# A change to a kernel

A Trainium2 kernel in raw Bass. Each change is traced through the code before it is run; then its result is given, and at the end why.

## The inputs

From the reference program:

~~~python
D_MODEL = 1024
BATCH = 1
SEQ = 1024
DEPTH = 2
DEC_BATCH = 1
DEC_SEQ = 32
PAST_LEN = 256
CHUNK = 64
N_MIXERS = 2
N_GDN_LAYERS = (DEPTH + 1) // 2
N_MLSTM_LAYERS = DEPTH // 2
GDN_HEADS = 8
GDN_DK = 128
GDN_DV = 128
GDN_KW = GDN_HEADS * GDN_DK
GDN_VW = GDN_HEADS * GDN_DV
GDN_QKV = 2 * GDN_KW + GDN_VW
GDN_IN = GDN_QKV + GDN_VW + 2 * GDN_HEADS
CONV_W = 4
DT_MIN = 1e-3
DT_MAX = 0.1
ML_HEADS = 8
ML_DK = 64
ML_DV = 128
ML_KW = ML_HEADS * ML_DK
ML_VW = ML_HEADS * ML_DV
ML_IN = 2 * ML_KW + 2 * ML_VW + 2 * ML_HEADS
FFN_HIDDEN = ((-(-8 * D_MODEL // 3)) + 255) // 256 * 256
RMS_EPS = 1e-6
L2_EPS = 1e-6
NEG = -1e30
kernel_name = "hybrid_gdn_mlstm_streaming_step"
_drawn_inputs = setup_inputs
def setup_inputs(seed: int = 0) -> dict:
    key = jax.random.key(seed)
    ks = jax.random.split(key, 24)
    f32 = jnp.float32
    NG, NM = N_GDN_LAYERS, N_MLSTM_LAYERS
    def nrm(k, shape, s):
        return s * jax.random.normal(k, shape, f32)
    dt = jnp.exp(jax.random.uniform(ks[10], (NG, GDN_HEADS), f32, math.log(DT_MIN), math.log(DT_MAX)))
    return {
        "x_prompt": nrm(ks[0], (BATCH, SEQ, D_MODEL), 1.0),
        "x_sample": nrm(ks[1], (DEC_BATCH, DEC_SEQ, D_MODEL), 1.0),
        "state_gdn_conv": nrm(ks[2], (NG, DEC_BATCH, CONV_W - 1, GDN_QKV), 1.0),
        "state_gdn_S": nrm(ks[3], (NG, DEC_BATCH, GDN_HEADS, GDN_DK, GDN_DV), 0.1),
        "state_mlstm_C": nrm(ks[4], (NM, DEC_BATCH, ML_HEADS, ML_DK, ML_DV), 0.3),
        "state_mlstm_n": nrm(ks[5], (NM, DEC_BATCH, ML_HEADS, ML_DK), 0.3),
        "state_mlstm_m": nrm(ks[6], (NM, DEC_BATCH, ML_HEADS), 1.0),
        "norm_mix": 1.0 + nrm(ks[7], (DEPTH, D_MODEL), 0.01),
        "gdn_w_in": nrm(ks[8], (NG, D_MODEL, GDN_IN), D_MODEL ** -0.5),
        "gdn_conv_w": nrm(ks[9], (NG, CONV_W, GDN_QKV), CONV_W ** -0.5),
        "gdn_a_log": jnp.log(jax.random.uniform(ks[11], (NG, GDN_HEADS), f32, 1.0, 16.0)),
        "gdn_dt_bias": dt + jnp.log(-jnp.expm1(-dt)),
        "gdn_norm": 1.0 + nrm(ks[12], (NG, GDN_DV), 0.01),
        "gdn_w_out": nrm(ks[13], (NG, GDN_VW, D_MODEL), GDN_VW ** -0.5),
        "ml_w_in": nrm(ks[14], (NM, D_MODEL, ML_IN), D_MODEL ** -0.5),
        "ml_b_i": nrm(ks[15], (NM, ML_HEADS), 0.1),
        "ml_b_f": 3.0 + nrm(ks[16], (NM, ML_HEADS), 0.5),
        "ml_norm": 1.0 + nrm(ks[17], (NM, ML_VW), 0.01),
        "ml_w_out": nrm(ks[18], (NM, ML_VW, D_MODEL), ML_VW ** -0.5),
        "norm_ffn": 1.0 + nrm(ks[19], (DEPTH, D_MODEL), 0.01),
        "ffn_w_gu": nrm(ks[20], (DEPTH, D_MODEL, 2 * FFN_HIDDEN), D_MODEL ** -0.5),
        "ffn_w_down": nrm(ks[21], (DEPTH, FFN_HIDDEN, D_MODEL), FFN_HIDDEN ** -0.5),
        "norm_final": 1.0 + nrm(ks[22], (D_MODEL,), 0.01),
    }
def setup_inputs(seed=0):
    import zlib
    import numpy as np
    out = dict(_drawn_inputs(seed))
    spreads = {}
    factors = {'gdn_norm': 5.902, 'ml_norm': 8.0, 'norm_ffn': 4.747, 'norm_final': 5.652}
    for name, (base, spread) in spreads.items():
        noise = np.random.default_rng([zlib.crc32(name.encode()), seed]).standard_normal(out[name].shape)
        drawn = base * np.exp(spread * noise) if base else spread * noise
        out[name] = __import__('jax').numpy.asarray(drawn.astype(out[name].dtype))
    for name, factor in factors.items():
        out[name] = (out[name] * factor).astype(out[name].dtype)
    return out
~~~

## The kernel

This version passes the check below. Parts that the changes do not touch are left out, as marked.

~~~python
import math
from contextlib import ExitStack
import concourse.bass as bass
from concourse import mybir
ALU = mybir.AluOpType
ACT = mybir.ActivationFunctionType
AX = mybir.AxisListType
F32 = mybir.dt.float32
F32R = mybir.dt.float32r
BF16 = mybir.dt.bfloat16
P = 128
PROMPT = 1024
SAMPLE = 32
TOK = PROMPT + SAMPLE
D = 1024
KB = D // P
NU = 3
UNIT = TOK // NU
HEADS = 8
DK, DV = 128, 128
# ... lines 21 to 23 left out
TILES = 9
BATCHES = 3
# ... lines 26 to 28 left out
CW = GCOL + SAMPLE
CPAD = GCOL + P
CU = CW // NU
LEVELS = 7
RMS_EPS = 1e-6
# ... lines 34 to 38 left out
def unit_cols(n):
    return slice(n * UNIT, (n + 1) * UNIT)
# ... lines 41 to 53 left out
def split_product(pe, out, w_hi, w_lo, rhs_hi, rhs_lo, first, last):
    pe.matmul(out, w_hi, rhs_hi, start=first, stop=False)
    pe.matmul(out, w_hi, rhs_lo, start=False, stop=False)
    return pe.matmul(out, w_lo, rhs_hi, start=False, stop=last)
# ... lines 58 to 60 left out
    def __init__(self, nc, tk, ctx, sem, name, ring, stages=2):
# ... lines 62 to 64 left out
        self.hi = buf("hi", [P, ring, KB, P], F32R)
        self.lo = buf("lo", [P, ring, KB, P], F32R)
# ... lines 67 to 94 left out
    B = 6
    U = 4 * NU + NU * KB
    ps, x = tk.ps, tk.x
# ... lines 98 to 100 left out
        ws = WeightStream(nc, tk, ctx, sem, tag, B)
# ... lines 102 to 196 left out
def norm_phase(nc, tk, gain, tag, spill, first=None):
    ps, x = tk.ps, tk.x
    H = KB // 2
    BY_POOL = 5
    with ExitStack() as ctx:
# ... lines 202 to 204 left out
        sq = buf("sq", [P, 2, KB, UNIT], F32)
# ... lines 206 to 208 left out
        sq_done, ss_done, ln_done, r_done = sem("sq_done"), sem("ss_done"), sem("ln_done"), sem("r_done")
# ... lines 210 to 254 left out
        def _(dve):
            def low(n):
                dve.wait_ge(hi_done, n + 1)
                cols = unit_cols(n)
# ... lines 259 to 276 left out
        def _(pool):
            if first:
                first[1](pool)
            for n in range(NU):
                pool.wait_ge(hi_done, n + 1)
                cols = unit_cols(n)
# ... lines 283 to 286 left out
    ps, x = tk.ps, tk.x
# ... lines 288 to 353 left out
def store_phase(nc, tk, gain, y_prompt, y_sample):
    ps, x = tk.ps, tk.x
    with ExitStack() as ctx:
# ... lines 357 to 359 left out
        sq = buf("sq", [P, KB, UNIT], F32)
        r = buf("r", [P, TOK], F32)
        rows = buf("rows", [P, 2, D], F32)
        g_in, sq_done, ss_done, ln_done, r_done, y_done = (
# ... lines 364 to 371 left out
        def _(sp):
            sp.dma_start(g[:], gain.rearrange("(k p) -> p k", p=P), allow_slow_non_contiguous=True).then_inc(g_in, 16)
            for c in range(TILES):
                sp.wait_ge(copied, 2 * (c + 1))
                dst = y_prompt[0, c * P:(c + 1) * P] if c < TILES - 1 else y_sample[0]
# ... lines 377 to 397 left out
        def _(act):
            nc.scalar.preload_act_table_set("natural_log_exp_and_others")
            for n in range(NU):
# ... lines 401 to 404 left out
                nc.scalar.activation(r[:, unit_cols(n)], ps[:, 4 + n, 0:UNIT], ACT.Ln, bias=tk.eps[:, 0:1],
                                     scale=1.0 / D).then_inc(ln_done, 1)
# ... lines 407 to 425 left out
def out_phase(nc, tk, w_out, tag):
    ps, x = tk.ps, tk.x
    with ExitStack() as ctx:
        sem = semaphores(nc, ctx, tag)
        buf = lambda s, *a: ctx.enter_context(nc.sbuf_tensor(f"{tag}_{s}", *a))
        ws = WeightStream(nc, tk, ctx, sem, tag, 2)
# ... lines 432 to 478 left out
        def _(dve):
            for k in range(KB):
                dve.wait_ge(hi_done, k + 1)
                nc.vector.tensor_tensor(tk.lo[:, k], x[:, k], tk.hi[:, k].bitcast(F32),
                                        ALU.subtract).then_inc(lo_done, 1)
            dve.wait_ge(x_in, 16)
            with dve.Fori(0, KB // 2) as t:
                for b in range(2):
                    for n in range(NU):
                        dve.wait_ge(unit_done, t * 6 + (6 + 3 * b + n + 1))
                        cols = x[:, bass.ds(t * 2 + b, 1), unit_cols(n)].rearrange("p a t -> p (a t)")
                        nc.vector.tensor_tensor(cols, cols, ps[:, 3 * b + n, 0:UNIT],
                                                ALU.add).then_inc(added, 1)
def gdn_phase(nc, tk, a):
    ps = tk.ps
    B = 4
    U = B * NU
# ... lines 496 to 503 stand in the diff
            taps[divmod(start + tap, LEVELS)] = (ch, tap)
    SUMS = ((0, 1), (2, 3), (), (4,), (5,), (), ())
# ... lines 506 to 511 stand in the diff
        buf = lambda s, *a: ctx.enter_context(nc.sbuf_tensor(f"gdn_{s}", *a))
        ws = WeightStream(nc, tk, ctx, sem, "gdn", 2)
# ... lines 514 to 518 left out
        R = HIST * 3 * HEADS
        tails_turned, tails_copied, tails_out = sem("tails_turned"), sem("tails_copied"), sem("tails_out")
        gain = buf("gain", [P, 1], F32)
# ... lines 522 to 526 left out
        hg = buf("head_gates", [P, NQ + 1, TILES], F32)
        sq = buf("sq", [P, 2, CU], F32)
        rs = buf("rs", [P, 2, CU], F32)
        gam = buf("gam", [P, BATCHES, P], F32)
        exp_d = buf("exp_d", [P, BATCHES, P], F32)
        mt = buf("mt", [P, BATCHES, P], F32)
        mt_l = buf("mt_level", [P, 2, BATCHES, P], F32)
        wz = buf("wz", [P, BATCHES, P], F32)
        z = buf("z", [P, 2, 2, BATCHES, P], F32)
        att = buf("att", [P, 2, BATCHES, P], F32)
        qd = buf("qd", [P, 2, BATCHES, P], F32)
        k_tail = buf("k_tail", [P, 2, BATCHES, P], F32)
        v_tok = buf("v_tok", [P, 2, BATCHES, P], F32)
# ... lines 540 to 545 stand in the diff
                                                         sem("z_silu_done"))
        taps_taken, frames_taken, cols_taken = sem("taps_taken"), sem("frames_taken"), sem("cols_taken")
        sq_done, ss_done, ln_done, rs_done, unit_len = (sem("sq_done"), sem("ss_done"), sem("ln_done"),
                                                        sem("rs_done"), sem("unit_len_done"))
        osq_done, oss_done, oln_done, ors_done = sem("osq_done"), sem("oss_done"), sem("oln_done"), sem("ors_done")
        prep_done, expd_done, e_done, gam_done = sem("prep_done"), sem("expd_done"), sem("e_done"), sem("gam_done")
        made = sem("att_mt_qd_done")
        tok_done = sem("tok_done")
        level_masked, z_first, z_done = sem("level_masked"), sem("z_first_done"), sem("z_done")
        wz_done, wz_copied, pz_done = sem("wz_done"), sem("wz_copied"), sem("pz_done")
        chain, y_done, vn_done, o_done, s_done = (sem("chain"), sem("y_done"), sem("vn_done"), sem("o_done"),
                                                  sem("s_done"))
        s_in, s_out, s_init = sem("state_landed"), sem("state_stored"), sem("state_zeroed")
        o_normed, final_done = sem("o_normed"), sem("final_done")
        block = ctx.enter_context(nc.Block())
        @block.sync
        def _(sp):
            def weights(t, ahead, b):
                ws.load(sp, t * B + (ahead * B + b), b % 2, w_in[:, :, bass.ds(t * P + (ahead * P + b * D), P)])
# ... lines 565 to 595 left out
        def _(pool):
# ... lines 597 to 603 left out
            def mask(t, r, l):
                i = r * LEVELS + l
                pool.wait_ge(made, t * 9 + 3 * r + 3)
                if r > 0 or l >= 2:
                    pool.wait_ge(wz_done, t * 21 + (i - 1))
                nc.gpsimd.tensor_tensor(mt_l[:, i % 2], mt[:],
                                        tk.joins[:, l][:, None, :].to_broadcast([P, BATCHES, P]),
                                        ALU.mult).then_inc(level_masked, 1)
            def head(t, ahead):
                for r in range(BATCHES):
                    for l in range(LEVELS):
                        mask(t, r, l)
                        for first, k, b in ((2, 1, 1), (LEVELS + 1, 1, 2), (2 * LEVELS, 1, 3), (2 * LEVELS + 4, 2, 0)):
                            half = r * LEVELS + l - first
                            if half in (0, 1) and ahead >= k:
                                weights(t, k, b, (half,))
            for b in range(B):
# ... lines 621 to 623 left out
                head(t, 2)
            head(HEADS - 2, 1)
            head(HEADS - 1, 0)
# ... lines 627 to 657 stand in the diff
                for i in range(BATCHES):
                    mm = pe.matmul(ps[:, 2, i * P:(i + 1) * P],
                                   hg[:, NQ, 3 * r + i:3 * r + i + 1].to_broadcast([P, P]), tk.upto[:],
                                   start=True, stop=True)
                mm.then_inc(prep_done, 1)
                for bank, ch in ((3, 1), (4, 0)):
                    if r > 0 and bank == 4:
                        pe.wait_ge(z_done, t * 24 + 8 * r)
                    for i in range(BATCHES):
                        cols = tile_cols(3 * r + i)
                        mm = pe.matmul(ps[:, bank, i * P:(i + 1) * P], qkv[:, 1, cols], qkv[:, ch, cols],
# ... lines 669 to 673 left out
                pieces(r, 0, "P")
                pe.wait_ge(expd_done, t * 3 + (r + 1))
                pe.wait_ge(e_done, t * 3 + (r + 1))
                for i in range(BATCHES):
                    mm = pe.transpose(ps[:, 2, i * P:(i + 1) * P], qkv[:, 2, tile_cols(3 * r + i)], tk.ident[:])
                mm.then_inc(prep_done, 1)
# ... lines 680 to 704 stand in the diff
                g = c // 8
                if s % 3 == 0:
                    if c == 0:
                        pe.wait_ge(s_init, t + 1)
                    elif c < 8:
# ... lines 710 to 715 left out
                elif s % 3 == 1:
                    pe.wait_ge(y_done, t * 9 + (c + 1))
                    pe.matmul(ps[:, 6, P:2 * P], z[:, par, 1, i], y[:], start=True, stop=True).then_inc(chain, 1)
                else:
                    if c >= 1:
                        pe.wait_ge(o_done, t * 9 + c)
                    pe.matmul(ps[:, 7, 0:P], state[:, g], qd[:, par, i], start=True, stop=False)
                    pe.wait_ge(vn_done, t * 9 + (c + 1))
                    pe.matmul(ps[:, 7, 0:P], v_new[:], att[:, par, i], start=False, stop=True)
                    pe.matmul(ps[:, 6, 2 * P:3 * P], k_tail[:, par, i], v_new[:],
                              start=True, stop=True).then_inc(chain, 1)
            def head(t, more):
                n = 0
                def pieces(r, l, place):
                    nonlocal n
                    for _ in range(fill(r, l, place) if more else 0):
                        piece(t + 1, n)
                        n += 1
                pe.wait_ge(cols_taken, t + 1)
                pe.wait_ge(unit_len, t * 6 + 6)
                pe.wait_ge(silu_done, t * 3 + 3)
                for r in range(BATCHES + 1):
                    if r < BATCHES:
                        prepare(t, r, pieces)
                    for l in range(LEVELS):
                        if r < BATCHES:
                            join_w(t, r, l)
                        pieces(r, l, "A")
# ... lines 744 to 753 stand in the diff
                                pe.wait_ge(wz_copied, t * 21 + 21)
# ... lines 755 to 766 stand in the diff
            with pe.Fori(0, HEADS - 1) as t:
                head(t, True)
            head(HEADS - 1, False)
            pe.wait_ge(frames_taken, HEADS * 9)
            pe.wait_ge(oln_done, HEADS * 3)
# ... lines 772 to 774 left out
        def _(act):
            def evacuate(t, u, first):
                act.wait_ge(unit_done, t * U + (u + 1))
                b, n = u // NU, u % NU
                src = ps[:, u % 2, 0:UNIT]
                if b == 3:
                    dst = tk.x[:, bass.ds(t, 1), unit_cols(n)].rearrange("p a t -> p (a t)")
                    act.sem_inc(ws.act_checked, 1)
                    nc.scalar.copy(dst, src).then_inc(evacuated, 1)
                    return
                if b == 2:
                    act.wait_ge(conv_done, t * 3 + 1)
                elif not first:
                    act.wait_ge(conv_done, (t - 1) * 3 + (3, 2)[b])
                start = HIST + n * UNIT
                if n < NU - 1:
                    nc.scalar.copy(raw[:, b % 2, start:start + UNIT], src).then_inc(evacuated, 1)
                else:
                    cut = PROMPT - n * UNIT
                    nc.scalar.copy(raw[:, b % 2, start:start + cut], src[:, 0:cut])
                    nc.scalar.copy(raw[:, b % 2, PROMPT + 2 * HIST:], src[:, cut:]).then_inc(evacuated, 1)
            def silu(h, ch):
                act.wait_ge(conv_done, h * 3 + (ch + 1))
                place = conv[:, ch] if ch < 2 else qkv[:, 2, 0:CW]
                nc.scalar.activation(place, place, ACT.Silu).then_inc(silu_done, 1)
            def z_silu(h, n):
                act.wait_ge(evacuated, h * U + (2 + 3 * NU + n + 1))
                act.sem_inc(ws.act_checked, 1)
                place = tk.x[:, bass.ds(h, 1), unit_cols(n)].rearrange("p a t -> p (a t)")
                nc.scalar.activation(place, place, ACT.Silu).then_inc(z_silu_done, 1)
            def square(h, i):
                if i < 2:
                    act.wait_ge(silu_done, h * 3 + 2)
                else:
                    act.wait_ge(ss_done, h * 6 + (i - 1))
                nc.scalar.activation(sq[:, i % 2], conv[:, i // 3, i % 3 * CU:(i % 3 + 1) * CU],
                                     ACT.Square).then_inc(sq_done, 1)
            def root(h, i):
                act.wait_ge(ss_done, h * 6 + (i + 1))
                if i >= 2:
                    act.wait_ge(unit_len, h * 6 + (i - 1))
                dst = rs[:, i % 2]
                nc.scalar.activation(dst, ps[:, 2 + i % 4, 0:CU], ACT.Ln, bias=tk.eps[:, 0:1]).then_inc(ln_done, 1)
                act.wait_ge(ln_done, h * 6 + (i + 1))
                if i < 3:
                    nc.scalar.activation(dst, dst, ACT.Exp, scale=-0.5, bias=tk.log_dk[:, 0:1]).then_inc(rs_done, 1)
# ... lines 821 to 849 stand in the diff
                    op = nc.scalar.mul(k_tail[:, par, i], ps[:, 5, i * P:(i + 1) * P],
                                       hg[:, 3, 3 * r + i:3 * r + i + 1])
                op.then_inc(tok_done, 1)
                pieces(r, 0, "P")
                act.wait_ge(prep_done, t * 15 + (5 * r + 5))
                nc.scalar.copy(v_tok[:, par], ps[:, 2, 0:3 * P].rearrange("p (i c) -> p i c", i=3)).then_inc(tok_done, 1)
            def copy_w(t, r, l):
                i = r * LEVELS + l
                act.wait_ge(wz_done, t * 21 + (i + 1))
                nc.scalar.copy(wz[:], ps[:, 3, 0:3 * P].rearrange("p (i c) -> p i c", i=3)).then_inc(wz_copied, 1)
            def chain_step(t, r, s):
# ... lines 861 to 864 left out
                elif s % 3 == 2:
                    act.wait_ge(chain, t * 27 + (3 * c + 3))
                    w = P if c < 8 else SAMPLE
                    nc.scalar.copy(o[:, c * P:c * P + w], ps[:, 7, 0:w]).then_inc(o_done, 1)
            def head(t, more):
                n = 0
# ... lines 871 to 878 stand in the diff
                for r in range(BATCHES + 1):
                    if r < BATCHES:
                        prepare(t, r, pieces)
                    for l in range(LEVELS):
                        if r < BATCHES:
                            copy_w(t, r, l)
# ... lines 885 to 906 stand in the diff
                                silu(t + 1, 2)
# ... lines 908 to 924 stand in the diff
            for ch in range(3):
                silu(0, ch)
                evacuate(0, 3 * NU + ch, True)
            nc.scalar.preload_act_table_set("natural_log_exp_and_others")
# ... lines 929 to 937 left out
        def _(dve):
            def take(dst, src):
                return nc.vector.tensor_scalar(dst, src, 1.0, None, ALU.mult)
            def take_taps(h):
                take(hw[:], conv_w[:, :, bass.ds(h, 1)].rearrange("p k a -> p (k a)")).then_inc(taps_taken, 1)
# ... lines 943 to 945 left out
            def convolve(h, ch, tap):
                src, slot = raw[:, ch % 2], ch % 2
                out = conv[:, ch] if ch < 2 else qkv[:, 2, 0:CW]
                if tap == 0:
                    dve.wait_ge(evacuated, h * U + (2 + NU * (ch + 1)))
                    past = hist[:, :, bass.ds(h, 1)].rearrange("p (f c) a -> p c (f a)", c=3)[:, ch]
                    take(raw[:, slot, GCOL:GCOL + HIST], past).then_inc(frames_taken, 1)
                    for g, start in ((0, PROMPT), (1, PROMPT + HIST + SAMPLE)):
                        dst = tails[:, g, :, bass.ds(h, 1)].rearrange("p (f c) a -> p c (f a)", c=3)[:, ch]
                        take(dst, raw[:, slot, start:start + HIST]).then_inc(frames_taken, 1)
                    dve.wait_ge(frames_taken, h * 9 + 3 * (ch + 1))
                    dve.wait_ge(taps_taken, h + 1)
                    nc.vector.tensor_scalar(out, src[:, 0:CW], hw[:, ch:ch + 1], None,
                                            ALU.mult).then_inc(conv_steps, 1)
                    return
                dve.wait_ge(conv_steps, h * 9 + (3 * ch + tap))
                nc.vector.scalar_tensor_tensor(
                    out=out, in0=src[:, tap:tap + CW], scalar=hw[:, tap * 3 + ch:tap * 3 + ch + 1],
                    in1=out, op0=ALU.mult, op1=ALU.add).then_inc(conv_done if tap == TAPS - 1 else conv_steps, 1)
            def scale(h, i):
                cols = slice(i % 3 * CU, (i % 3 + 1) * CU)
                dve.wait_ge(rs_done, h * 6 + (i + 1))
                nc.vector.tensor_tensor(qkv[:, i // 3, cols], conv[:, i // 3, cols], rs[:, i % 2],
                                        ALU.mult).then_inc(unit_len, 1)
# ... lines 970 to 976 stand in the diff
                                                        scalar=hg[:, 1, c:c + 1], in1=tk.later_neg[:],
                                                        op0=ALU.subtract, op1=ALU.add)
                op.then_inc(e_done, 1)
                if r == 2:
                    dve.wait_ge(chain, t * 27 + 9)
# ... lines 982 to 988 stand in the diff
                if r > 0:
                    dve.wait_ge(level_masked, t * 21 + 7 * r)
                grid = lambda bank: ps[:, bank, 0:3 * P].rearrange("p (i c) -> p i c", i=3)
                nc.vector.tensor_tensor(mt[:], grid(3), gam[:], ALU.mult).then_inc(made, 1)
                nc.vector.tensor_tensor(att[:, par], grid(4), gam[:], ALU.mult).then_inc(made, 1)
                if r < 2:
                    op = nc.vector.tensor_tensor(qd[:, par].rearrange("p i c -> p (i c)"),
                                                 qkv[:, 0, 3 * r * P:(3 * r + 3) * P],
                                                 exp_d[:].rearrange("p i c -> p (i c)"), ALU.mult)
                else:
                    for i in range(BATCHES):
                        op = nc.vector.tensor_tensor(qd[:, par, i], qkv[:, 0, tile_cols(3 * r + i)], exp_d[:, i], ALU.mult)
                op.then_inc(made, 1)
            def join(t, r, l):
# ... lines 1003 to 1011 stand in the diff
                c = 3 * r + i
                g = c // 8
                if s % 3 == 0:
                    dve.wait_ge(chain, t * 27 + (3 * c + 1))
                    dve.wait_ge(tok_done, t * 6 + (2 * r + 2))
                    nc.vector.scalar_tensor_tensor(out=y[:], in0=ps[:, 6, 0:P], scalar=hg[:, 2, c:c + 1],
                                                   in1=v_tok[:, par, i], op0=ALU.mult, op1=ALU.add).then_inc(y_done, 1)
                elif s % 3 == 2:
                    dve.wait_ge(chain, t * 27 + (3 * c + 3))
# ... lines 1021 to 1026 stand in the diff
                        prepare(t, r)
                    for l in range(LEVELS):
                        if r > 0 and 2 * l < 9:
# ... lines 1030 to 1033 left out
                            chain_step(t, r - 1, 2 * l + 1)
                        if (r, l) == (0, 2):
                            dve.wait_ge(s_out, t * 32 + 32)
# ... lines 1037 to 1065 stand in the diff
                for tap in range(TAPS):
                    convolve(0, ch, tap)
            for i in range(6):
                scale(0, i)
# ... lines 1070 to 1075 left out
def gdn_prologue(nc, tk, a, w_in, ws, gates, conv_w, hist, gain, raw, qkv, rows, ab_t):
    ps = tk.ps
    R, RH = TAPS * 3 * HEADS, HIST * 3 * HEADS
    with ExitStack() as ctx:
# ... lines 1080 to 1084 left out
        tmp = buf("tmp", [P, 4, TILES, HEADS], F32)
# ... lines 1086 to 1088 left out
        step = sem("gate_steps")
# ... lines 1090 to 1152 left out
        def _(dve):
# ... lines 1154 to 1158 left out
            for n in range(NU):
                dve.wait_ge(ab_done, n + 1)
                nc.vector.tensor_copy(ab_t[:, unit_cols(n)], ps[0:2 * H, n, 0:UNIT]).then_inc(ab_copied, 1)
# ... lines 1162 to 1165 left out
            nc.vector.tensor_tensor(tmp[:, 0], ab[:, :, 0:H], dtb[:][:, None, :].to_broadcast([P, TILES, H]),
                                    ALU.add).then_inc(step, 1)
            after(4)
            nc.vector.tensor_scalar(tmp[:, 3], tmp[:, 0], 0.0, None, ALU.max).then_inc(copied, 1)
            dve.wait_ge(copied, 3)
            nc.vector.scalar_tensor_tensor(out=tmp[:, 1], in0=tmp[:, 3], scalar=-2.0, in1=tmp[:, 0],
                                           op0=ALU.mult, op1=ALU.add).then_inc(step, 1)
            after(7)
            nc.vector.tensor_tensor(tmp[:, 0], tmp[:, 3], tmp[:, 1], ALU.add).then_inc(step, 1)
            after(9)
            nc.vector.scalar_tensor_tensor(out=gates[:, 5], in0=tmp[:, 0], scalar=-1.0,
                                           in1=rate[:][:, None, :].to_broadcast([P, TILES, H]),
                                           op0=ALU.mult, op1=ALU.mult).then_inc(step, 1)
            after(10)
# ... lines 1180 to 1186 stand in the diff
            nc.vector.tensor_scalar(gates[:, 0, TILES - 1], gates[:, 0, TILES - 1],
                                    tk.upto[:, SAMPLE - 1:SAMPLE], None, ALU.mult).then_inc(step, 2)
# ... lines 1189 to 1191 left out
            nc.vector.scalar_tensor_tensor(out=gates[:, 3].rearrange("p c h -> p (c h)"),
                                           in0=gates[:, 1].rearrange("p c h -> p (c h)"), scalar=-1.0,
                                           in1=ps[:, 7, 0:TILES * H], op0=ALU.mult, op1=ALU.add).then_inc(step, 1)
            after(21)
            nc.vector.tensor_scalar(gates[:, 2], tmp[:, 0], -1.0, None, ALU.mult).then_inc(step, 1)
            dve.wait_ge(step, 22)
def mlstm_phase(nc, tk, a):
    ps = tk.ps
    B = 3
    U = B * NU
# ... lines 1202 to 1204 left out
    NQ = 5
    with ExitStack() as ctx:
        sem = semaphores(nc, ctx, "ml", again=True)
        buf = lambda s, *sh: ctx.enter_context(nc.sbuf_tensor(f"ml_{s}", *sh))
        ws = WeightStream(nc, tk, ctx, sem, "ml", 3, stages=3)
        gates = buf("gates", [P, NQ + 1, TILES, HEADS], F32)
        gain = buf("gain", [P, HEADS], F32)
# ... lines 1212 to 1214 left out
        hg = buf("head_gates", [P, NQ + 1, TILES], F32)
# ... lines 1216 to 1218 left out
        sq = buf("sq", [P, 2, UNIT], F32)
        rs = buf("rs", [P, NU, UNIT], F32)
# ... lines 1221 to 1231 left out
        prep_done, qsc_done, e_done, exp_done = sem("prep_done"), sem("q_scale_done"), sem("e_done"), sem("exp_done")
# ... lines 1233 to 1235 left out
        sq_done, ss_done, v_done, ln_done, rs_done = (sem("sq_done"), sem("ss_done"), sem("v_done"), sem("ln_done"),
                                                      sem("rs_done"))
        negative_done, den2_done, clamped = sem("negative_done"), sem("den2_done"), sem("clamped")
        o_normed, final_done, m_out = sem("o_normed"), sem("final_done"), sem("m_stored")
# ... lines 1240 to 1301 left out
        def _(pe):
            def piece(t, n):
                u, third = n // 3, n % 3
                b, cols = u // NU, unit_cols(u % NU)
                if n % 9 == 0:
                    ws.wait_ready(pe, t * B + b)
                if third == 0:
                    pe.wait_ge(evacuated, t * U + max(u + 1, 2))
                for k in range(3 * third, min(3 * third + 3, KB)):
                    mm = split_product(pe, ps[:, u % 2, 0:UNIT], ws.hi[:, b, k], ws.lo[:, b, k],
                                       tk.hi[:, k, cols], tk.lo[:, k, cols], k == 0, k == KB - 1)
                if third == 2:
                    mm.then_inc(unit_done, 1)
# ... lines 1315 to 1320 left out
            def prepare(t, r, pieces):
# ... lines 1322 to 1326 left out
                for i in range(BATCHES):
                    cols = slice((3 * r + i) * P, (3 * r + i + 1) * P)
# ... lines 1329 to 1344 left out
            def chunk(t, r, i):
                par, c = r % 2, 3 * r + i
# ... lines 1347 to 1372 left out
            def head(t, more):
                n = 0
                def pieces(count):
                    nonlocal n
                    for _ in range(count if more else 0):
                        piece(t + 1, n)
                        n += 1
# ... lines 1380 to 1397 left out
        def _(act):
            def evacuate(t, u, first):
                act.wait_ge(unit_done, t * U + (u + 1))
                b, n = u // NU, u % NU
                src = ps[:, u % 2, 0:UNIT]
                if b == 2:
                    dst = tk.x[:, bass.ds(t, 1), unit_cols(n)].rearrange("p a t -> p (a t)")
                    act.sem_inc(ws.act_checked, 1)
                    nc.scalar.copy(dst, src).then_inc(evacuated, 1)
                    return
                if not first:
                    act.wait_ge(taken, (t - 1) * 3 + (2 + b))
                if b == 0:
                    nc.scalar.copy(raw[0:MDK, 0, unit_cols(n)], src[0:MDK])
                    nc.scalar.copy(raw[0:MDK, 1, unit_cols(n)], src[MDK:P]).then_inc(evacuated, 1)
                else:
                    nc.scalar.copy(raw[:, 2, unit_cols(n)], src).then_inc(evacuated, 1)
            def gate(t, n):
                act.wait_ge(evacuated, t * U + (2 + 2 * NU + n + 1))
                act.sem_inc(ws.act_checked, 1)
                place = tk.x[:, bass.ds(t, 1), unit_cols(n)].rearrange("p a t -> p (a t)")
                nc.scalar.activation(place, place, ACT.Sigmoid).then_inc(gated, 1)
            def prepare(t, r, pieces):
                par = r % 2
# ... lines 1422 to 1451 left out
                def pieces(count):
                    nonlocal n
                    for _ in range(count if more else 0):
                        if n % 3 == 2:
                            evacuate(t + 1, n // 3, False)
                        n += 1
# ... lines 1458 to 1579 left out
    ps = tk.ps
    H = HEADS
    R = TILES * H
# ... lines 1583 to 1594 left out
        ab_done, ab_copied, step = sem("if_done"), sem("if_copied"), sem("steps")
        flat = lambda t: t.rearrange("p c h -> p (c h)")
# ... lines 1597 to 1704 left out
        tk = Trunk()
        tk.ps = ctx.enter_context(nc.psum_tensor("ps", [P, 8, 512], F32))
        tk.x_dram = nc.dram_tensor("x_kept", (P, KB, TOK), F32).ap()
        tk.ones, tk.ident, tk.upto = buf("ones", [P, P], F32), buf("ident", [P, P], F32), buf("upto", [P, P], F32)
        tk.later_neg = buf("later_neg", [P, P], F32)
        tk.joins = buf("joins", [P, LEVELS, P], BF16)
        tk.eps, tk.one, tk.log_dk = buf("eps", [P, 1], F32), buf("one", [P, 1], F32), buf("log_dk", [P, 1], F32)
        tk.hi, tk.lo = buf("act_hi", [P, KB, TOK], F32R), buf("act_lo", [P, KB, TOK], F32R)
        tk.x = buf("x", [P, KB, TOK], F32)
# ... lines 1714 to 1745 left out
~~~

## The check

Each version is built for the chip and then run in the instruction-level simulator with its race detector on. The run must end, and the outputs must be finite and agree with the reference within bounds. A version can fail by a data race, a semaphore race, a deadlock, NaN or inf, wrong values, a read of memory that it has not written, or a refusal by the build. The simulator fills memory that was never written with NaN and refuses most reads of bytes that still belong to an earlier tile.

## Change 1, to the kernel above

~~~diff
--- before.py
+++ after.py
@@ -496,8 +496,8 @@
     w_in = a["gdn_w_in"][0].rearrange("(k p) f -> p k f", p=P)
     def fill(r, l, place):
         if r == BATCHES:
-            return 1 if place == "A" and l < 4 else 0
-        return {"P": 2, "A": 1, "B": 1 if r == 2 and l < 3 else 0}[place]
+            return {"A": 1, "B": 1, "T": 5}[place] if l < 4 else 0
+        return {"P": (10, 5, 5)[r], "A": 2, "B": 1}[place]
     taps = {}
     for ch, start in enumerate((LEVELS, 2 * LEVELS, 2 * LEVELS + 4)):
         for tap in range(TAPS):
@@ -506,6 +506,9 @@
     SQUARES = ((2, 3), (), (4, 5), (), (), (), ())
     ROOTS = ((), (0,), (1,), (2, 3), (4,), (5,), ())
     SCALED = ((), (), (0,), (1,), (2, 3), (4,), (5,))
+    O_SUMS = ((), (), (), (), (), (0, 1), ())
+    O_SQUARES = ((0,), (1,), (), (), (), (), ())
+    O_ROOTS = ((), (), (), (), (), (0,), (1,))
     NQ = 5
     with ExitStack() as ctx:
         sem = semaphores(nc, ctx, "gdn", again=True)
@@ -540,6 +543,7 @@
         y = buf("y", [P, P], F32)
         v_new = buf("v_new", [P, P], F32)
         state = buf("state", [P, 2, DV], F32)
+        o_work = [b.rearrange("p i c -> p (i c)")[:, 0:UNIT] for b in (mt[:], mt_l[:, 0], mt_l[:, 1])]
         gdn_prologue(nc, tk, a, w_in, ws, gates, conv_w, hist, gain, raw, qkv, tail_rows, conv[0:2 * HEADS].rearrange("p a c -> p (a c)"))
         unit_done, evacuated = sem("unit_done"), sem("evacuated")
         conv_steps, conv_done, silu_done, z_silu_done = (sem("conv_steps"), sem("conv_done"), sem("silu_done"),
@@ -627,31 +631,31 @@
         @block.tensor
         def _(pe):
             def piece(t, n, only_third=None):
-                u, third = n // 3, n % 3
+                u, k = n // KB, n % KB
                 b, cols = u // NU, unit_cols(u % NU)
-                if n % 9 == 0:
+                if n % (NU * KB) == 0:
                     ws.wait_ready(pe, t * B + b)
-                if third == 0:
+                if k == 0:
                     pe.wait_ge(evacuated, t * U + (u + 1))
-                for k in range(3 * third, min(3 * third + 3, KB)):
-                    mm = split_product(pe, ps[:, u % 2, 0:UNIT], ws.hi[:, b % 2, k], ws.lo[:, b % 2, k],
-                                       tk.hi[:, k, cols], tk.lo[:, k, cols], k == 0, k == KB - 1)
-                if third == 2:
+                mm = split_product(pe, ps[:, u % 2, 0:UNIT], ws.hi[:, b % 2, k], ws.lo[:, b % 2, k],
+                                   tk.hi[:, k, cols], tk.lo[:, k, cols], k == 0, k == KB - 1)
+                if k == KB - 1:
                     mm.then_inc(unit_done, 1)
             def sums(h, i):
                 pe.wait_ge(sq_done, h * 6 + (i + 1))
                 if i >= 4:
                     pe.wait_ge(ln_done, h * 6 + (i - 3))
                 pe.matmul(ps[:, 2 + i % 4, 0:CU], tk.ones[:], sq[:, i % 2], start=True, stop=True).then_inc(ss_done, 1)
-            def o_sums(t, n):
+            def o_sums(t, n, more):
                 pe.wait_ge(osq_done, t * 3 + (n + 1))
-                if n == 0:
+                bank = (4, 5, 6)[n]
+                if n == 2:
                     pe.wait_ge(s_done, t * 9 + 9)
-                    pe.wait_ge(o_done, t * 9 + 9)
-                if n == 2:
-                    pe.wait_ge(oln_done, t * 3 + 1)
-                pe.matmul(ps[:, 6 + n % 2, 0:UNIT], tk.ones[:], sq[:, n % 2, 0:UNIT],
-                          start=True, stop=True).then_inc(oss_done, 1)
+                else:
+                    pe.wait_ge(z_done, t * 24 + 24)
+                    if more:
+                        pe.wait_ge(ln_done, t * 6 + (6 + 3 + n))
+                pe.matmul(ps[:, bank, 0:UNIT], tk.ones[:], o_work[n], start=True, stop=True).then_inc(oss_done, 1)
             def prepare(t, r, pieces):
                 if r > 0:
                     pe.wait_ge(tok_done, t * 6 + 2 * r)
@@ -680,25 +684,27 @@
             def join_w(t, r, l):
                 par, i = r % 2, r * LEVELS + l
                 pe.wait_ge(level_masked, t * 21 + (i + 1))
-                pe.wait_ge(z_first, t * 21 + (r * 7 + l)) if l else pe.wait_ge(z_done, t * 24 + (r * 8 + 1))
+                pe.wait_ge(z_first, t * 18 + (r * 6 + l)) if l else pe.wait_ge(z_done, t * 24 + (r * 8 + 1))
                 if l == 0:
                     pe.wait_ge(made, t * 9 + (3 * r + 3))
                 for i in range(BATCHES):
                     mm = pe.matmul(ps[:, 3, i * P:(i + 1) * P], mt_l[:, (r * LEVELS + l) % 2, i], z[:, par, 0, i],
                                    start=True, stop=True)
                 mm.then_inc(wz_done, 1)
-            def join_z(t, r, l):
+            def join_z(t, r, l, pieces):
                 par, i = r % 2, r * LEVELS + l
                 pe.wait_ge(wz_copied, t * 21 + (i + 1))
                 pe.wait_ge(z_done, t * 24 + (r * 8 + l + 1))
                 if l == 0:
                     pe.wait_ge(tok_done, t * 6 + (2 * r + 2))
-                for i in range(BATCHES):
-                    mm = pe.matmul(ps[:, 4, i * P:(i + 1) * P], z[:, par, 1, i], wz[:, i], start=True, stop=True)
-                mm.then_inc(pz_done, 1)
+                if 0 < l < LEVELS - 1:
+                    for i in range(BATCHES):
+                        mm = pe.matmul(ps[:, 4, i * P:(i + 1) * P], z[:, par, 1, i], wz[:, i], start=True, stop=True)
+                    mm.then_inc(pz_done, 1)
                 for i in range(BATCHES):
                     mm = pe.matmul(ps[:, 5, i * P:(i + 1) * P], wz[:, i], z[:, par, 1, i], start=True, stop=True)
                 mm.then_inc(pz_done, 1)
+                pieces(r, l, "B")
             def chain_step(t, r, s):
                 par, i = r % 2, s // 3
                 c = 3 * r + i
@@ -744,10 +750,11 @@
                         if r > 0 and 2 * l < 9:
                             chain_step(t, r - 1, 2 * l)
                         if r < BATCHES:
-                            join_z(t, r, l)
+                            join_z(t, r, l, pieces)
+                        else:
+                            pieces(r, l, "B")
                         if r > 0 and 2 * l + 1 < 9:
                             chain_step(t, r - 1, 2 * l + 1)
-                        pieces(r, l, "B")
                         if more and r == BATCHES:
                             if l == 0:
                                 pe.wait_ge(tok_done, t * 6 + 6)
@@ -755,12 +762,11 @@
                                 pe.wait_ge(z_done, t * 24 + 24)
                             for i in SUMS[l]:
                                 sums(t + 1, i)
-                for n_o in range(NU):
-                    if more and n_o < 2:
-                        piece(t + 1, n)
-                        n += 1
-                    o_sums(t, n_o)
-            for n in range(36):
+                        for u in O_SUMS[l] if r == BATCHES else ():
+                            o_sums(t, u, more)
+                pieces(BATCHES, 0, "T")
+                o_sums(t, 2, more)
+            for n in range(U * KB):
                 piece(0, n)
             for i in range(6):
                 sums(0, i)
@@ -821,29 +827,28 @@
                 else:
                     nc.scalar.activation(dst, dst, ACT.Exp, scale=-0.5).then_inc(rs_done, 1)
             def o_square(t, n):
-                if n == 2:
-                    act.wait_ge(oss_done, t * 3 + 1)
-                nc.scalar.activation(sq[:, n % 2, 0:UNIT], o[:, unit_cols(n)], ACT.Square).then_inc(osq_done, 1)
+                if n == 0:
+                    act.wait_ge(wz_done, t * 21 + 21)
+                    act.wait_ge(level_masked, t * 21 + 21)
+                act.wait_ge(o_done, t * 9 + (3, 6, 9)[n])
+                nc.scalar.activation(o_work[n], o[:, unit_cols(n)], ACT.Square).then_inc(osq_done, 1)
             def o_root(t, n):
                 act.wait_ge(oss_done, t * 3 + (n + 1))
-                if n == 2:
-                    act.wait_ge(o_normed, t * 3 + 1)
-                dst = rs[:, n % 2, 0:UNIT]
-                nc.scalar.activation(dst, ps[:, 6 + n % 2, 0:UNIT], ACT.Ln, bias=tk.eps[:, 0:1],
+                nc.scalar.activation(o_work[n], ps[:, 4 + n, 0:UNIT], ACT.Ln, bias=tk.eps[:, 0:1],
                                      scale=1.0 / DV).then_inc(oln_done, 1)
                 act.wait_ge(oln_done, t * 3 + (n + 1))
-                nc.scalar.activation(dst, dst, ACT.Exp, scale=-0.5).then_inc(ors_done, 1)
+                nc.scalar.activation(o_work[n], o_work[n], ACT.Exp, scale=-0.5).then_inc(ors_done, 1)
             def prepare(t, r, pieces):
+                act.wait_ge(e_done, t * 3 + (r + 1))
+                nc.scalar.activation(gam[:], gam[:], ACT.Exp).then_inc(gam_done, 1)
                 act.wait_ge(prep_done, t * 15 + (5 * r + 1))
                 if r > 0:
                     act.wait_ge(made, t * 9 + 3 * r)
+                d = ps[:, 2, 0:3 * P].rearrange("p (i c) -> p i c", i=3)
+                nc.scalar.activation(exp_d[:], d, ACT.Exp).then_inc(expd_done, 1)
                 if r == 2:
                     act.wait_ge(chain, t * 27 + 9)
                     act.wait_ge(y_done, t * 9 + 3)
-                d = ps[:, 2, 0:3 * P].rearrange("p (i c) -> p i c", i=3)
-                nc.scalar.activation(exp_d[:], d, ACT.Exp).then_inc(expd_done, 1)
-                act.wait_ge(e_done, t * 3 + (r + 1))
-                nc.scalar.activation(gam[:], gam[:], ACT.Exp).then_inc(gam_done, 1)
                 act.wait_ge(prep_done, t * 15 + (5 * r + 4))
                 par = r % 2
                 for i in range(BATCHES):
@@ -871,8 +876,8 @@
                 def pieces(r, l, place):
                     nonlocal n
                     for _ in range(fill(r, l, place) if more else 0):
-                        if n % 3 == 2:
-                            evacuate(t + 1, n // 3, False)
+                        if n % KB == KB - 1:
+                            evacuate(t + 1, n // KB, False)
                         n += 1
                 nc.scalar.preload_act_table_set("natural_log_exp_and_others")
                 act.wait_ge(cols_taken, t + 1)
@@ -885,22 +890,24 @@
                         pieces(r, l, "A")
                         if r > 0 and 2 * l < 9:
                             chain_step(t, r - 1, 2 * l)
+                        pieces(r, l, "B")
                         if r > 0 and 2 * l + 1 < 9:
                             chain_step(t, r - 1, 2 * l + 1)
-                        pieces(r, l, "B")
-                        if (r, l) == (2, 1):
-                            for u in range(NU):
-                                z_silu(t, u)
-                        if not more:
-                            continue
-                        if (r, l) == (2, 2):
+                        if r == 2 and 1 <= l < 1 + NU:
+                            z_silu(t, l - 1)
+                        if r == BATCHES:
+                            for u in O_SQUARES[l]:
+                                o_square(t, u)
+                        if more and (r, l) == (2, 2):
                             silu(t + 1, 0)
-                        if (r, l) == (2, 4):
+                        if not more and (r, l) == (2, 4):
+                            nc.scalar.preload_act_table_set("natural_log_exp_and_others")
+                        if more and (r, l) == (2, 4):
                             silu(t + 1, 1)
-                        if (r, l) == (2, 5):
+                        if more and (r, l) == (2, 5):
                             square(t + 1, 0)
                             square(t + 1, 1)
-                        if r == BATCHES:
+                        if more and r == BATCHES:
                             for i in SQUARES[l]:
                                 square(t + 1, i)
                             if l == 1:
@@ -908,17 +915,11 @@
                                 nc.scalar.preload_act_table_set("natural_log_exp_and_others")
                             for i in ROOTS[l]:
                                 root(t + 1, i)
-                act.wait_ge(o_done, t * 9 + 9)
-                if more:
-                    act.wait_ge(ss_done, t * 6 + 12)
-                    act.wait_ge(unit_len, t * 6 + 12)
-                o_square(t, 0)
-                o_square(t, 1)
-                if more:
-                    evacuate(t + 1, U - 1, False)
-                o_root(t, 0)
+                        if r == BATCHES:
+                            for u in O_ROOTS[l]:
+                                o_root(t, u)
+                pieces(BATCHES, 0, "T")
                 o_square(t, 2)
-                o_root(t, 1)
                 o_root(t, 2)
             for u in range(3 * NU):
                 evacuate(0, u, True)
@@ -970,7 +971,6 @@
             def prepare(t, r):
                 par = r % 2
                 dve.wait_ge(prep_done, t * 15 + (5 * r + 1))
-                dve.wait_ge(expd_done, t * 3 + (r + 1))
                 for i in range(BATCHES):
                     c = 3 * r + i
                     op = nc.vector.scalar_tensor_tensor(out=gam[:, i], in0=ps[:, 2, i * P:(i + 1) * P],
@@ -982,7 +982,7 @@
                 for i in range(BATCHES):
                     c = 3 * r + i
                     op = nc.vector.tensor_scalar(z[:, par, :, i], tk.ident[:][:, None, :].to_broadcast([P, 2, P]),
-                                                 hg[:, 0, c:c + 1], None, ALU.mult)
+                                                 hg[:, 0, c:c + 1], -1.0, ALU.mult, ALU.mult)
                 op.then_inc(z_done, 1)
                 dve.wait_ge(gam_done, t * 3 + (r + 1))
                 dve.wait_ge(prep_done, t * 15 + (5 * r + 3))
@@ -1003,9 +1003,17 @@
                 par, i = r % 2, r * LEVELS + l
                 flat = lambda h: z[:, par, h].rearrange("p i c -> p (i c)")
                 dve.wait_ge(z_done, t * 24 + (8 * r + l + 1))
-                dve.wait_ge(pz_done, t * 42 + (2 * i + 1))
-                nc.vector.tensor_tensor(flat(0), flat(0), ps[:, 4, 0:3 * P], ALU.subtract).then_inc(z_first, 1)
-                dve.wait_ge(pz_done, t * 42 + (2 * i + 2))
+                if l == 0:
+                    dve.wait_ge(wz_copied, t * 21 + (i + 1))
+                    for j in range(BATCHES):
+                        c = 3 * r + j
+                        op = nc.vector.scalar_tensor_tensor(out=z[:, par, 0, j], in0=wz[:, j], scalar=hg[:, 0, c:c + 1],
+                                                            in1=z[:, par, 0, j], op0=ALU.mult, op1=ALU.add)
+                    op.then_inc(z_first, 1)
+                elif l < LEVELS - 1:
+                    dve.wait_ge(pz_done, t * 36 + (12 * r + 2 * l))
+                    nc.vector.tensor_tensor(flat(0), flat(0), ps[:, 4, 0:3 * P], ALU.subtract).then_inc(z_first, 1)
+                dve.wait_ge(pz_done, t * 36 + (12 * r + min(2 * l + 1, 12)))
                 nc.vector.tensor_tensor(flat(1), flat(1), ps[:, 5, 0:3 * P], ALU.subtract).then_inc(z_done, 1)
             def chain_step(t, r, s):
                 par, i = r % 2, s // 3
@@ -1021,6 +1029,15 @@
                     dve.wait_ge(s_done, t * 9 + c) if c else dve.wait_ge(s_init, t + 1)
                     nc.vector.scalar_tensor_tensor(out=state[:, g], in0=state[:, g], scalar=hg[:, 4, c:c + 1],
                                                    in1=ps[:, 6, 2 * P:3 * P], op0=ALU.mult, op1=ALU.add).then_inc(s_done, 1)
+            def finish(t, n):
+                dve.wait_ge(ors_done, t * 3 + (n + 1))
+                cols = o[:, unit_cols(n)]
+                nc.vector.scalar_tensor_tensor(out=cols, in0=cols, scalar=gain[:, 0:1], in1=o_work[n],
+                                               op0=ALU.mult, op1=ALU.mult).then_inc(o_normed, 1)
+                dve.wait_ge(z_silu_done, t * 3 + (n + 1))
+                dve.wait_ge(o_normed, t * 3 + (n + 1))
+                dst = tk.x[:, bass.ds(t, 1), unit_cols(n)].rearrange("p a t -> p (a t)")
+                nc.vector.tensor_tensor(dst, dst, cols, ALU.mult).then_inc(final_done, 1)
             def head(t, more):
                 for r in range(BATCHES + 1):
                     if r < BATCHES:
@@ -1037,29 +1054,21 @@
                             nc.vector.memset(state[:, 0], 0.0).then_inc(s_init, 1)
                             if more:
                                 take_taps(t + 1)
-                        if not more:
-                            continue
-                        if (r, l) in taps:
+                        if more and (r, l) in taps:
                             if (r, l) == (2, 1):
                                 dve.wait_ge(prep_done, t * 15 + 15)
                             convolve(t + 1, *taps[r, l])
-                        if r == BATCHES:
+                        if more and r == BATCHES:
                             for i in SCALED[l]:
                                 if i == 3:
                                     dve.wait_ge(chain, t * 27 + 25)
                                 scale(t + 1, i)
+                finish(t, 0)
                 if more:
                     dve.wait_ge(tok_done, t * 6 + 6)
                     take_columns(t + 1)
-                for n in range(NU):
-                    dve.wait_ge(ors_done, t * 3 + (n + 1))
-                    cols = o[:, unit_cols(n)]
-                    nc.vector.scalar_tensor_tensor(out=cols, in0=cols, scalar=gain[:, 0:1], in1=rs[:, n % 2, 0:UNIT],
-                                                   op0=ALU.mult, op1=ALU.mult).then_inc(o_normed, 1)
-                    dve.wait_ge(z_silu_done, t * 3 + (n + 1))
-                    dve.wait_ge(o_normed, t * 3 + (n + 1))
-                    dst = tk.x[:, bass.ds(t, 1), unit_cols(n)].rearrange("p a t -> p (a t)")
-                    nc.vector.tensor_tensor(dst, dst, cols, ALU.mult).then_inc(final_done, 1)
+                finish(t, 1)
+                finish(t, 2)
             take_taps(0)
             take_columns(0)
             for ch in range(3):
@@ -1180,7 +1189,7 @@
             nc.vector.tensor_scalar(gates[:, 5, TILES - 1], gates[:, 5, TILES - 1],
                                     tk.upto[:, SAMPLE - 1:SAMPLE], None, ALU.mult).then_inc(step, 1)
             after(12)
-            nc.vector.tensor_scalar(tmp[:, 3], tmp[:, 2], 1.0, None, ALU.add).then_inc(step, 1)
+            nc.vector.tensor_scalar(tmp[:, 3], tmp[:, 2], 1.0, -1.0, ALU.add, ALU.mult).then_inc(step, 1)
             after(13)
             nc.vector.reciprocal(gates[:, 0], tmp[:, 3]).then_inc(step, 1)
             after(14)
~~~

### Trace

1. Hunks in order.
- `fill`: new counts per place, adds place "T". Tables `O_SUMS`, `O_SQUARES`, `O_ROOTS` are new.
- `o_work`: views of `mt`, `mt_l[:, 0]`, `mt_l[:, 1]`, first UNIT columns, in place of `sq`/`rs`.
- PE `piece`: one k block per piece. `o_sums`: banks 4, 5, 6.
- PE `join_w`/`join_z`: `z_first` 18 per head, `pz_done` 36 per head, bank 4 skipped at l = 0 and 6, pieces "B" moved inside.
- PE `head`: tail reordered.
- ACT `o_square`/`o_root`: on `o_work`. ACT `prepare`: gam Exp moved ahead of the exp_d Exp. ACT `head`: schedule changed.
- DVE `prepare`: the wait on `expd_done` removed; z built with an extra -1.
- DVE `join`: l = 0 uses `wz` and hg row 0. DVE `finish` factored out of `head`.
- Prologue: the denominator is negated, so gates row 0 is negated.

2. Piece counts. r=0 gives 10 + 7*(2+1) = 31. r=1 and r=2 give 5 + 21 = 26 each. r=3 gives 4*2 = 8 plus T 5. The total is 31+26+26+13 = 96, equal to U*KB = 12*8. PE and ACT both use A, chain, B, odd chain in the same order, and ACT evacuates when `n % KB == KB - 1`, which is where PE increments `unit_done`. The counts agree.

3. Do the convolutions still find their units? ch0 starts at tap slot (1,0) and needs unit 2, finished at n=23, inside r=0. ch1 starts at (2,0) and needs unit 5, n=47, in r=1 (36 pieces by the P of r=1, then 3 per level: l=3). ch2 starts at (2,4) and needs unit 8, n=71: 57+5 = 62, so n=71 is the tenth after it, at l=3. Each is ready earlier in the order, and the evacuation of unit 6 (n=55, r=1, l=6) waits for conv of ch0, done at (1,3). No cycle appears here; the weight-load lines are left out.

4. Are `pz_done` and `z_first` counts right? Per r: l=0 gives 1, l=1..5 give 2 each, l=6 gives 1: 12, so 36 per head. At l=3 the first product is number 1+2*2+1 = 6 = 2l, the second 7 = 2l+1. At l=6, min(13, 12) = 12. `z_first` happens for l=0..5: 6 per r, 18 per head. `join_w` at l=6 waits r*6+6. All agree. The skipped update of `z[:, par, 0]` at l=6 has no later reader, since the chain uses half 1.

5. Signs. Row 0 becomes -1/(1+e), and `hg[:, 0, c:c + 1], -1.0, ALU.mult, ALU.mult` makes z diag(+beta) again. At l=0 the old product was diag(beta)·wz subtracted; the new `wz*(-beta) + z` is the same. wz is read after `wz_copied`, and the next `copy_w` waits for a `wz_done` that PE issues after `z_first`. Other readers of row 0 in unprinted lines cannot be checked.

6. `o_work` lifetimes. `o_square(t, 0)` waits `wz_done` t*21+21 and `level_masked` t*21+21, so PE has read mt_l and Pool has read mt. DVE writes mt for the next head after `finish(t, 2)` in its own stream, and Pool's first mask waits `made` of that head. These close.

7. o_sums banks. For n=0, `ln_done` 6+3 covers root 2 in bank 4; n=1 covers root 3 in bank 5. Does the next head's write of bank 5 follow ACT's Ln of n=1? PE's `o_sums(t, 2)` waits `osq_done` t*3+3, and that Square follows `o_root(t, 1)` on ACT, a strict FIFO. Bank 4's Ln precedes it too.

8. Now PSUM bank 2 in `prepare`. The old DVE wait on `expd_done` kept DVE's read of bank 2 after ACT's read. With it gone, do the two collide? ACT now begins with `act.wait_ge(e_done, t * 3 + (r + 1))`, and `e_done` rides on DVE's last read of `ps[:, 2, ...]`. ACT's exp_d read of bank 2 comes afterwards, so the collision is closed by that line.

9. The removed wait also covered a second thing: DVE's later reads of `exp_d`. At t=0, r=0 DVE runs: `prep_done` 1; three gam writes, `e_done` 1; z writes; `dve.wait_ge(gam_done, t * 3 + (r + 1))` = 1; `prep_done` 3; mt, att; then qd from `exp_d[:].rearrange("p i c -> p (i c)")`. What orders that read after ACT's write?
- `gam_done`: ACT now issues `activation(gam[:], gam[:], ACT.Exp).then_inc(gam_done, 1)` first, and `activation(exp_d[:], d, ACT.Exp).then_inc(expd_done, 1)` after it. `gam_done` = 1 therefore says nothing of exp_d. In the old order exp_d preceded gam, so it would have covered it.
- `prep_done` 5r+3 = 3: PE increments once for the bank 2 product and, by the indices ACT uses (5r+4 for bank 5, 5r+5 for the v transposes), for banks 3 and 4. PE's `pe.wait_ge(expd_done, ...)` stands after these, before the v transposes, so count 3 does not include it.
- `level_masked` applies only when r > 0 and counts masks of the previous r.

10. Could a left-out line hold the wait? The two DVE hunks and the printed lines between and after them run without a gap from `par = r % 2` to `op.then_inc(made, 1)`: numbers 971 to about 1001 are all present. None names `expd_done`. The same holds at r=1 (gam_done 2, exp_d second write) and at r=2, where the qd loop reads `exp_d[:, i]`.

11. In time, mt and att take two DVE instructions while ACT does one Exp of 384 columns, so the values may well come out right. That is timing only; DVE and ACT are separate processors joined by semaphores alone, as the Trainium skill's architecture page states. On ACT's side the overwrite is guarded for r > 0 by `made` 3r and at r = 0 of a later head by `cols_taken`, so only the read-after-write direction is open.

12. Weighing: counts, signs and PSUM handovers hold. The open place is exp_d: ACT writes it after the increment that DVE waits for, and no other edge reaches the qd read. It is met at the first head's r=0. No deadlock or build refusal was found ahead of it. The forecast is a data race on `exp_d` between ACT's Exp and DVE's qd multiply.

Verdict before the run: it fails with a data race (chance of passing: 5 in 100).

### Result

The version failed with a data race.

~~~text
RaceCondition: Single-core race (core 0)
READ(gdn_exp_d) without proper synchronization with prior op WRITE(gdn_exp_d) which is Activation instruction #60, but this READ is only synchronized with Activation instructions through #59.
Prior Instruction I-2915 : ACT Activation wait:S[gdn_prep_done]>=R[Activation_tmp_2912] out=[dt.float32@gdn_exp_d_set:[[384, 128], [1, 384]]] in=[dt.float32@ps_set+1024:[[4096, 128], [1, 384]], 0, 1, 0] func=ActivationFunctionType.Exp  update:S[gdn_expd_done]++1
Current Instruction I-3568 : DVE TensorTensor out=[dt.float32@gdn_qd_set:[[768, 128], [1, 384]]] in=[dt.float32@gdn_qkv_set:[[3465, 128], [1, 384]], dt.float32@gdn_exp_d_set:[[384, 128], [1, 384]]] op=AluOpType.mult  update:S[gdn_att_mt_qd_done]++1
~~~

## Trying a fix

Step 9 found this fault: WRITE #60 is the `exp_d` Exp (I-2915), the READ is the `qd` multiply (I-3568), and `gam_done` covers Activation only through #59. Repair: a DVE wait on `expd_done` directly before `qd`, keeping the new ACT order.

~~~diff
--- before.py
+++ after.py
@@ -992,4 +992,5 @@
                 nc.vector.tensor_tensor(mt[:], grid(3), gam[:], ALU.mult).then_inc(made, 1)
                 nc.vector.tensor_tensor(att[:, par], grid(4), gam[:], ALU.mult).then_inc(made, 1)
+                dve.wait_ge(expd_done, t * 3 + (r + 1))
                 if r < 2:
                     op = nc.vector.tensor_tensor(qd[:, par].rearrange("p i c -> p (i c)"),
~~~

The count `t * 3 + (r + 1)` is reached only when the `exp_d` Exp of this head and `r` has completed, so both forms of the `qd` read are ordered. ACT needs only `e_done`, `prep_done` 5r+1 and `made` 3r for that Exp, all incremented earlier, so no cycle arises. The remaining risk is a second fault hidden by this one, in the `o_work` reuse or the left-out lines; the printed handovers close. Chance of passing: 90 in 100.

The patched version passed the check.

The run confirms that one DVE wait on `expd_done` before qd closes the race; the patched version was not run on a chip. The patch cures the fault: the wait names the very write that qd reads. ACT keeps gam before `exp_d`, and mt and att still need not wait for it. The patch puts back, at a later place, the wait on `expd_done` that the change had removed, and keeps the rest of the change; no hunk was tested alone.

## Why change 1 failed

The rule comes from the code and the message: DVE's read of `exp_d` must be ordered after ACT's write, by a wait on that write's own increment or on another increment that is ordered after the write, whichever engine raises it. Before the change the removed wait gave this, and `gam_done` gave it again.

On a chip, ACT and DVE run independently, and the Trainium skill's architecture page calls unsynchronised access to shared memory a real hazard. The mt and att multiplies between may hide it by timing (not run).

The trace in hindsight. Step 9 decided it, and step 10 rightly ruled out a left-out wait. The recount agrees: 31+26+26+13 = 96 pieces, 12 `pz_done` per r, 18 `z_first` per head.

The patched version passes, which bears out steps 2 to 8 in the simulator: counts, signs, `o_work` lifetimes and banks 4 to 6. Step 7 followed banks 4 and 5 and left out bank 6, whose write by `o_sums(t, 2)` waits for `s_done` t*9+9, raised with DVE's last read of that bank in the head. Steps 3 and 5 left weight loads and other readers of gates row 0 to unprinted lines. Step 9's second and third `prep_done` increments were inferred from ACT's indices, since PE's lines for them are left out.

To carry over. When a change reorders two instructions on one engine or drops a wait, list every later access, on another engine or, off TensorE, on the same one, that conflicts with what came before it: the readers of each output, the writers of whatever was read or written, and in PSUM another engine's readers and writers of the same bank and quadrant too. Check that each is still ordered, directly or through another engine, by a wait on that particular earlier access's own increment or on another increment that is ordered after that access has completed, or, on the same engine, by an explicit drain.
